# A change to a kernel

A Trainium2 kernel in raw Bass. Each change is traced through the code before it is run; then its result is given, and at the end why.

## The inputs

From the reference program:

~~~python
D_MODEL = 1024
BATCH = 1
SEQ = 512
DEPTH = 2
N_MIXERS = 2
N_GLA_LAYERS = (DEPTH + 1) // 2
N_SWA_LAYERS = DEPTH // 2
GLA_HEADS = 4
GLA_DK = D_MODEL // 2
GLA_DV = D_MODEL
GLA_HK = GLA_DK // GLA_HEADS
GLA_HV = GLA_DV // GLA_HEADS
GLA_GATE_RANK = 16
GLA_GATE_NORMALIZER = 16.0
GLA_CHUNK = 64
GLA_IN = 2 * GLA_DK + 2 * GLA_DV + GLA_GATE_RANK
SWA_HEAD_DIM = 64
SWA_Q_HEADS = D_MODEL // SWA_HEAD_DIM
SWA_GROUP = 8
SWA_KV_HEADS = SWA_Q_HEADS // SWA_GROUP
SWA_WINDOW = 128
SWA_BLOCK = SWA_WINDOW
SWA_IN = (SWA_Q_HEADS + 2 * SWA_KV_HEADS) * SWA_HEAD_DIM
D_FF = 4 * D_MODEL
NORM_EPS = 1e-6
POOL_WINDOWS = (2, 4, 8, 16)
POOL_GROUP = D_MODEL // 8
POOL_WIDTH = POOL_GROUP * len(POOL_WINDOWS)
SSM_D_INNER = D_MODEL
SSM_HEAD_DIM = 64
SSM_HEADS = SSM_D_INNER // SSM_HEAD_DIM
SSM_GROUPS = 2
SSM_STATE = 128
SSM_CONV = 4
SSM_CHUNK = 128
SSM_CONV_DIM = SSM_D_INNER + 2 * SSM_GROUPS * SSM_STATE
EVEN_IN = POOL_WIDTH + SSM_D_INNER + SSM_CONV_DIM + SSM_HEADS
def setup_inputs(seed=0):
    out = dict(first_inputs(seed))
    for name, value in second_inputs(seed + 1).items():
        if name != "x":
            out[name + "_2"] = value
    return out
def setup_inputs(seed=0):
    import zlib
    import numpy as np
    out = dict(_drawn_inputs(seed))
    spreads = {}
    factors = {'gla_b_gate_up': 8.0,
     'swa_sinks': 7.274,
     'pool_scale_2': 3.714,
     'conv_b_2': 8.0,
     'd_skip_2': 8.0,
     'ssm_norm_w_2': 4.522,
     'q_norm_w_2': 8.0,
     'kv_norm_w_2': 5.023,
     'fgate_b_2': 29.944}
    for name, (base, spread) in spreads.items():
        noise = np.random.default_rng([zlib.crc32(name.encode()), seed]).standard_normal(out[name].shape)
        drawn = base * np.exp(spread * noise) if base else spread * noise
        out[name] = __import__('jax').numpy.asarray(drawn.astype(out[name].dtype))
    for name, factor in factors.items():
        out[name] = (out[name] * factor).astype(out[name].dtype)
    return out
~~~

## The kernel

This version passes the check below. Parts that the changes do not touch are left out, as marked.

~~~python
import itertools
from contextlib import ExitStack
from dataclasses import dataclass
import numpy as np
import concourse.bass as bass
from concourse import mybir
F32 = mybir.dt.float32
F32R = mybir.dt.float32r
U32 = mybir.dt.uint32
BF16 = mybir.dt.bfloat16
ALU = mybir.AluOpType
ACT = mybir.ActivationFunctionType
AX = mybir.AxisListType.X
P = 128
T = 512
NT = 4
D = 1024
# ... lines 18 to 24 left out
C_ID, C_PW, C_TRIB, C_TRI, C_ONE, C_NEGM, C_SWA = 0, 128, 144, 272, 400, 528, 656
NCONST = 912
V_MIXPRE, V_MLPPRE, V_BQ, V_BK, V_PSC, V_CW, V_CB, V_SN, V_QN, V_KN = 0, 16, 32, 40, 42, 46, 94, 106, 114, 118
NV = 120
# ... lines 29 to 61 left out
        self.sem, self.n, self.at = sem, 0, {}
    def tick(self, *key, by=1):
        self.n += by
        if key:
            self.at[key] = self.n
        return by
# ... lines 68 to 72 left out
    def wait_ge(self, sig, *key):
        value = sig.n if not key else sig.at[key] if self.counted else sig.at.get(key, 0)
        if self.passed.get(sig, 0) < value:
            self.passed[sig] = value
            self.e.wait_ge(sig.sem, value)
# ... lines 78 to 83 left out
def program(nc, d, out):
    with ExitStack() as ctx:
# ... lines 86 to 89 left out
        def sb(name, shape, dt=F32):
            n = int(np.prod(shape[1:])) * 4
            t = at(name, base[0], shape, dt)
            base[0] += (n + 31) // 32 * 32
            return t
# ... lines 95 to 98 left out
        AH = sb("AH", [P, 8, T], F32R)
        al_off = base[0]
        AL = sb("AL", [P, 8, T], F32R)
        WH = sb("WH", [P, NS, RW], F32R)
        WL = sb("WL", [P, NS, RW], F32R)
        WS = sb("WS", [P, NS, RW])
        CK = sb("CK", [P, NCONST])
        VC = sb("VC", [P, NV])
        ROWS = sb("ROWS", [P, NR_])
        ST = sb("ST", [P, 256])
# ... lines 109 to 115 stand in the diff
        gb_end = base[0]
        X = sb("X", [P, NT, D])
        y_off = base[0]
        Y = sb("Y", [P, NT, D])
        tb_off = base[0]
        TB = sb("TB", [P, 2, D])
        assert base[0] <= end, base[0] - end
        PS = [ctx.enter_context(nc.psum_tensor(f"PS{i}", [P, 512], F32)) for i in range(8)]
# ... lines 124 to 134 left out
        TRI = CK[:, C_TRI:C_TRI + P]
        ONES = CK[:, C_ONE:C_ONE + P]
        NEGM = CK[:, C_NEGM:C_NEGM + P]
# ... lines 138 to 164 left out
        eXS = take("XS", [P, NT, D])
        eBC = take("BC", [P, 4, T])
        eBT = take("BT", [P, NT, 256])
        eCV = take("CV", [P, 4, T])
        eCB = take("CB", [P, 2, NT, P])
# ... lines 170 to 175 left out
        eAR = take("AR", [96, T], F32R)
        take = region("eg_", gb_off, gb_end)
        eACC0 = take("ACC0", [P, NT, T])
        eDF = take("DF", [P, 2, T])
        eACC1 = TB[:, :, :].rearrange("p a (b n) -> p (a b) n", b=2)
        eST = JUNK[:, :].rearrange("p (g n) -> p g n", g=2)
        eL = at("e_L", ah_off, [P, 3, NT, P])
        eM = at("e_M", ah_off + 3 * NT * P * 4, [P, 3, NT, P])
# ... lines 184 to 200 left out
        mm = Sig(ctx.enter_context(nc.semaphore("matmul_done")))
        sc = Sig(ctx.enter_context(nc.semaphore("scalar_done")))
        ve = Sig(ctx.enter_context(nc.semaphore("vector_done")))
        po = Sig(ctx.enter_context(nc.semaphore("pool_done")))
# ... lines 205 to 207 left out
        ld = {n: Sig(ctx.enter_context(nc.semaphore("ld_" + n))) for n in (
# ... lines 209 to 212 left out
        BA, BB = [0, 1, 2, 3], [4, 5, 6, 7]
        AHL = [(AH[:, k, :], AL[:, k, :]) for k in range(8)]
# ... lines 215 to 217 left out
        def cols(w, c0, n):
            return lambda kc: [(0, n, w[kc * P:(kc + 1) * P, c0:c0 + n])]
# ... lines 220 to 223 left out
        def stc(k, t):
            return ST[:, 96 + 4 * k + t:97 + 4 * k + t]
# ... lines 226 to 259 left out
        def weight_lo(e, w, i):
# ... lines 261 to 270 left out
        def weight_steps(put, e, w, name, nk, k0=0):
            for kc in range(k0, nk):
                put(e, w, first[name] + kc + NS)
                yield kc
        def gemm(e, w, name, kind, src, nk, xs, banks, ready, held, mw=P, head=None, tail=0, one_bank=False):
# ... lines 276 to 279 left out
            def one(kc, m, weight, x, cs=slice(0, T), start=False, stop=False):
                s, n, b = (i0 + kc) % NS, width(i0 + kc), banks[m]
                if kind == "F":
                    return e.matmul(PS[b][0:mw, cs], weight[:, s, m * mw:(m + 1) * mw], x[:, cs], start=start, stop=stop,
                                    skip_group_check=head is not None)
                c = m * n if one_bank else 0
                return e.matmul(PS[b][:, c:c + n], x[:, m * P:(m + 1) * P], weight[:, s, 0:n], start=start, stop=stop,
                                skip_group_check=head is not None or one_bank)
# ... lines 288 to 338 left out
                        q.then_inc(mm.sem, mm.tick("done", name, m))
# ... lines 340 to 354 left out
                        q.then_inc(mm.sem, mm.tick("done", name, m))
# ... lines 356 to 359 left out
        def narrow(e, w, name, src, b, xs, ready, held):
            if name not in first:
                first[name] = i = len(stream)
                rows = src[:, :].rearrange("(k p) c -> p k c", p=P)
# ... lines 364 to 376 left out
            q.then_inc(mm.sem, mm.tick("done", name, 0))
            mm.name("used", i)
        def run(steps):
            for _ in steps:
                pass
# ... lines 382 to 425 left out
        def feats(name):
            return lambda kc, half, rest=True: [(ve, "feat", name, half, kc) if rest else (sc, "feat", name, half, kc // 2)]
# ... lines 428 to 441 left out
        def pe_rms_close(e, w, name, wsrc, nk, xs, ready, held, evict="sum", head=None):
# ... lines 443 to 687 left out
                        e.activation(HH[:, j, :], HT[:, k, :], ACT.Square).then_inc(sc.sem, sc.tick("square", name, half, j))
# ... lines 689 to 835 left out
        def g_slot_free(h, k):
            j = g_slot(h, k)
            for h0 in range(h - 1, -1, -1):
                for k0 in range(3):
                    if g_slot(h0, k0) == j:
                        return [(po, "qdec", h0), (ve, "kinv", h0), (ve, "kend", h0)][k0]
            return (ve, "vecs")
# ... lines 843 to 866 stand in the diff
                held[gA[h]] = (ve, "q", h)
            narrow(e, w, "gla.r", gw, gB[0], AHL, feats("n0"), held)
            held[gB[0]] = (ve, "rank")
            def gate_in(t):
                b = gA[t]
# ... lines 872 to 878 left out
            for kc in gemm(e, w, "gla.k", "F", cols(gw, 512, 512), 8, AHL, gC, feats("n0"), held):
# ... lines 880 to 884 left out
            def decays(h):
# ... lines 886 to 888 left out
                w.wait_ge(ld["const"], 0)
# ... lines 890 to 934 left out
            def outputs(t):
                k = t % 2
                for h in range(4):
# ... lines 938 to 941 left out
                    q = e.matmul(PS[b][:, oc], gAT[:, k, h, :], Y[:, t, h * 256:(h + 1) * 256], start=True, stop=t == 0,
                                 skip_group_check=True)
                    if t:
                        w.wait_ge(ve, "state", t - 1, 3)
                        q = e.matmul(PS[b][:, oc], gQX[:, h, t, 0:P], gS[:, h, :], start=False, stop=True,
                                     skip_group_check=True)
# ... lines 948 to 975 left out
        def act_gla(e, w):
# ... lines 977 to 999 left out
            e.activation(MB[:, 2 * P:3 * P], IDENT, ACT.Copy).then_inc(sc.sem, sc.tick("masks"))
# ... lines 1001 to 1009 left out
            for kc in weight_steps(weight_hi, e, w, "gla.k", 8):
# ... lines 1011 to 1014 left out
                elif kc == 5:
                    for t in range(NT):
                        w.wait_ge(sc, "abs", t)
                        e.activation(gLN[:, t, :], gLN[:, t, :], ACT.Exp, scale=-1.0).then_inc(sc.sem, sc.tick("exp", t))
                elif kc == 6:
                    for t in range(NT):
                        w.wait_ge(sc, "exp", t)
                        e.activation(gLN[:, t, :], gLN[:, t, :], ACT.Ln, bias=1.0).then_inc(sc.sem, sc.tick("ln", t))
            for h in range(4):
                w.wait_ge(mm, "done", "gla.k", h)
                e.activation(gK[:, h, :], PS[gC[h]][:, :], ACT.Copy).then_inc(sc.sem, sc.tick("k", h))
            def decays(h):
# ... lines 1027 to 1029 left out
                e.activation(gE[j[0]], PS[b][:, :], ACT.Exp, scale=1.0 / 16).then_inc(sc.sem, sc.tick("dec", h))
                w.wait_ge(*g_slot_free(h, 1))
                e.activation(gE[j[1]], PS[b][:, :], ACT.Exp, scale=-1.0 / 16).then_inc(sc.sem, sc.tick("inv", h))
                w.wait_ge(ve, "last", h)
                e.activation(gBL[:, 1, h, :], gBL[:, 0, h, :], ACT.Exp, scale=1.0 / 16).then_inc(sc.sem, sc.tick("chunkdec", h))
                w.wait_ge(ve, "tocome", h)
                e.activation(gE[j[2]], gE[j[2]], ACT.Exp, scale=1.0 / 16).then_inc(sc.sem, sc.tick("end", h))
# ... lines 1037 to 1039 left out
            def values(cg, banks):
                for t in range(NT):
                    w.wait_ge(mm, "done", f"gla.v{cg}", t)
                    e.activation(Y[:, t, cg * 512:(cg + 1) * 512], PS[banks[t]][:, :], ACT.Copy).then_inc(
# ... lines 1044 to 1047 left out
            def squares(t):
                w.wait_ge(mm, "gout", t)
                for h in range(4):
                    w.wait_ge(sc)
                    e.activation(JUNK[:, 0:256], PS[gOUT[h]][:, (h % 2) * 256:(h % 2) * 256 + 256], ACT.Square,
                                 accum_out=ST[:, 80 + h:81 + h]).then_inc(sc.sem, sc.tick("gsq", t))
# ... lines 1054 to 1057 left out
            for kc in weight_steps(weight_hi, e, w, "gla.g0", 7):
                if kc in (2, 6):
                    squares(kc // 4)
# ... lines 1061 to 1063 left out
            for kc in weight_steps(weight_hi, e, w, "gla.g1", 6):
                if kc in (2, 5):
                    squares(2 + kc // 4)
            for t in range(NT):
                gate(t, 1)
            run(weight_steps(weight_hi, e, w, "gla.g1", 8, 6))
            act_feat(e, w, "gla.o", 0, gD, None, [(mm, "done", "gla.g1", 3)])
# ... lines 1071 to 1078 stand in the diff
            dve_norm_mid(e, w, "n0", 0)
            w.wait_ge(ve, "sq1")
            e.tensor_scalar(stc(2, 1), stc(0, 1), 1.0 / D, 1e-6, ALU.mult, ALU.add).then_inc(ve.sem, ve.tick("ms1"))
            w.wait_ge(sc, "sq", "n0", 1)
            w.wait_ge(ve, "ms1")
            e.scalar_tensor_tensor(stc(6, 1), stc(5, 1), 1.0 / D, stc(2, 1), ALU.mult, ALU.add).then_inc(
# ... lines 1085 to 1090 stand in the diff
                dve_norm_out(e, w, "n0", t)
            dve_feat(e, w, "n0", 0, BA, V_MIXPRE, [], range(2, 4))
            dve_feat(e, w, "n0", 1, BA, V_MIXPRE, [])
            e.tensor_tensor(PAIR[:, :], CK[0:96, C_ID:C_ID + 16], CK[0:96, C_ID + 32:C_ID + 48], ALU.add).then_inc(
                ve.sem, ve.tick("pair"))
            w.wait_ge(ld["rows"], 0)
# ... lines 1097 to 1119 left out
            for h in range(4):
# ... lines 1121 to 1141 left out
                e.tensor_tensor(ka, gKX[:, h, :, 64:128], dec[:, :, 1:2].broadcast_to((P, NT, 64)), ALU.mult).then_inc(
# ... lines 1143 to 1281 left out
        def pe_attention(e, w, A, held, steps):
            n, name = A.n, A.name
            for u in steps:
# ... lines 1285 to 1318 left out
                if 0 <= v < n:
# ... lines 1320 to 1329 left out
                    for i in range(0, H, per):
                        for kb in range(nk):
                            for par in range(2):
                                o = PS[b][64 * par:64 * par + 64, (c + i) * P:(c + i + per) * P]
                                q = e.matmul(o.rearrange("p (h n) -> p h n", h=per), G.v(2 * (c + i) + par, kb),
                                             p4[par][:, i:i + per, kb, :], start=kb == 0, stop=kb == nk - 1,
                                             skip_group_check=True)
# ... lines 1337 to 1339 left out
        def act_attention(e, w, A, steps):
            n, name = A.n, A.name
            for u in steps:
                G = A.ends(u - 4)
# ... lines 1344 to 1361 left out
                if u < n:
                    G, c, H = A.pairs[u]
                    W, gs, b = G.W, G.i % 3, A.sb + 2 * (u % 2)
                    for par in range(2):
# ... lines 1366 to 1369 left out
                        for i in range(H):
                            h = 2 * (c + i) + par
                            e.activation(S[:, i * W:(i + 1) * W], PS[b + par][:, i * W:(i + 1) * W], ACT.Exp,
                                         bias=SM[:, gs, 1, h:h + 1], scale=G.scale,
                                         accum_out=SM[:, gs, 2, h:h + 1]).then_inc(sc.sem, sc.tick("exp", name, u, par))
# ... lines 1375 to 1377 left out
        def dve_attention(e, w, A, steps):
            n, name = A.n, A.name
            for u in steps:
# ... lines 1381 to 1422 left out
                G = A.ends(u - 4)
# ... lines 1424 to 1477 left out
        def act_swa(e, w):
            act_feat(e, w, "mlp0", 1, BA, V_MIXPRE + 8, [])
            w.wait_ge(ve, "vecs")
            def q_out(g, ms=range(4)):
                for m in ms:
                    c = 4 * g + m
                    w.wait_ge(mm, "done", f"swa.q{g}", m)
                    for z in range(2):
                        r = slice(64 * z, 64 * z + 64)
                        e.activation(sQ[r, 2 * c + z, :], PS[(BB, BA)[g][m]][r, :], ACT.Identity,
                                     bias=VC[r, V_BQ + c:V_BQ + c + 1]).then_inc(sc.sem, sc.tick("swa.q", c))
# ... lines 1489 to 1551 left out
        def act_log1p(e, w, name, z, t1, u, ln):
# ... lines 1553 to 1555 left out
            e.activation(t1, t1, ACT.Exp, scale=-1.0).then_inc(sc.sem, sc.tick(name, "exp"))
# ... lines 1557 to 1572 left out
        ew = d["even_w_in_2"][0]
        eA, eB = BB, BA
        eX0 = eA[1:] + eA[:1]
        DTF = [eDT[:, j, :] for j in range(10)]
        DT = [a.rearrange("p (t e) -> p t e", t=NT) for a in DTF]
        U = TB[:, :, :].rearrange("p a (b n) -> p (a b) n", b=2)
        ACC = [eACC0, eACC1]
        EXS = [(ePH[:, k, :], ePL[:, k, :]) for k in range(4)] + AHL
        CONV_PART = ["ev.x0", "ev.x1", "ev.bc"]
        def conv_bank(c):
            return (eX0, eB, eB)[c // 4][c % 4]
        def heads(ap):
            return ap.rearrange("p (e v) -> p e v", v=64)
        def per_head(j, t, g):
            return DT[j][:, t, 8 * g:8 * g + 8].rearrange("p (e o) -> p e o", o=1).broadcast_to((P, 8, 64))
        def xe_buf(t, g):
# ... lines 1589 to 1594 stand in the diff
            run(gemm(e, w, "ev.u", "T", cols(ew, 0, 512), 8, AHL, eA, feats("mlp1"), held,
                     head=lambda: pe_feat(e, w, "mlp1", x_tile, lambda t: (ve, "x", "mlp1", t), 1, BA, held)))
            for t in range(NT):
                held[eA[t]] = (ve, "u", t)
            def pool_mean(g):
                b, gs = eA[g], slice(g * P, (g + 1) * P)
                w.wait_ge(*held[b])
                w.wait_ge(ld["bands"], 0)
# ... lines 1603 to 1609 left out
            def pool_mix(g):
                b = eA[g]
                w.wait_ge(ve, "mean", g)
                e.matmul(PS[b][:, :], ePW[:, g, :], eDF[:, g % 2, :], start=True, stop=True).then_inc(
                    mm.sem, mm.tick("mix", g))
# ... lines 1615 to 1667 left out
            def xs_tokens(c):
# ... lines 1669 to 1673 left out
                q.then_inc(mm.sem, mm.tick("xs", c))
# ... lines 1675 to 1687 left out
            def decay_rows():
                b = eA[3]
                w.wait_ge(*held[b])
                w.wait_ge(ve, "acs")
                for t in range(NT):
                    q = e.transpose(PS[b][0:16, t * P:(t + 1) * P], DT[2][:, t, :], IDENT)
                q.then_inc(mm.sem, mm.tick("rows"))
                held[b] = (ve, "rows")
            def products(g):
                b = eA[g]
                w.wait_ge(*held[b])
                w.wait_ge(sc, "silu", 11)
                for t in range(NT):
# ... lines 1701 to 1715 stand in the diff
                w.wait_ge(ve, "bt", 1)
                w.wait_ge(po, "xe", g, t)
                e.matmul(PS[b][:, :], eBT[:, t, g * P:(g + 1) * P], xe_buf(t, g), start=True, stop=True).then_inc(
                    mm.sem, mm.tick("state_in", g, t))
                held[b] = (ve, "st", g, t)
            def state_out(t, g):
# ... lines 1722 to 1764 stand in the diff
                                  held, BB, BA):
                if kc == 3:
                    ssm_feat(0)
                    ssm_feat(1)
            pe_feat(e, w, "ev.out", x_tile, lambda t: (ve, "x", "ev.out", t), 0, BA, held)
        def act_even(e, w):
            w.wait_ge(mm, "done", "mlp1.1", 3)
            load(e, "bands", (eBAND[:, :, :].rearrange("p a b -> p (a b)"), d["k_band"]),
                 (ePW[:, :, :], d["pool_w_2"][0].rearrange("g c d -> c g d")))
            act_feat(e, w, "mlp1", 1, BA, None, [])
            run(weight_steps(weight_hi, e, w, "ev.u", 8))
            def pool_mix(g):
                w.wait_ge(mm, "mix", g)
                e.activation(ePH[:, g, :], PS[eA[g]][:, :], ACT.Copy, scale=vcol(V_PSC + g)).then_inc(
                    sc.sem, sc.tick("mix", g))
# ... lines 1780 to 1783 left out
            def taps(c):
# ... lines 1785 to 1787 left out
                elif c < 8:
                    w.wait_ge(mm, "xs", c - 4)
                e.activation(eCV[:, c % 4, :], PS[conv_bank(c)][:, :], ACT.Identity, bias=vcol(V_CB + c),
                             scale=vcol(V_CW + 36 + c)).then_inc(sc.sem, sc.tick("tap", c))
            def silu(c):
                acc = eCV[:, c % 4, :]
                w.wait_ge(ve, "conv", c)
                e.activation(eBC[:, c - 8, :] if c >= 8 else acc, acc, ACT.Silu).then_inc(sc.sem, sc.tick("silu", c))
# ... lines 1796 to 1799 left out
            e.activation(eAR[:, :], CK[0:96, 0:T], ACT.Copy, scale=0.0).then_inc(sc.sem, sc.tick("rows0"))
            for kc in weight_steps(weight_hi, e, w, "ev.x0", 8):
# ... lines 1802 to 1809 left out
                elif kc == 3:
                    act_log1p(e, w, "softplus", DTF[0], DTF[1], DTF[2], DTF[4])
                    e.activation(ST[:, 140:156], ROWS[:, R_ALOG:R_ALOG + 16], ACT.Exp).then_inc(sc.sem, sc.tick("a"))
                elif kc == 7:
                    w.wait_ge(ve, "acs")
                    e.activation(DTF[3], DTF[2], ACT.Exp).then_inc(sc.sem, sc.tick("e3"))
                    w.wait_ge(ve, "tocome")
                    e.activation(DTF[4], DTF[4], ACT.Exp).then_inc(sc.sem, sc.tick("e4"))
                    w.wait_ge(ve, "total")
                    e.activation(DTF[5], DTF[5], ACT.Exp).then_inc(sc.sem, sc.tick("e5"))
            for g in range(2):
                for kc in weight_steps(weight_hi, e, w, ("ev.x1", "ev.z0")[g], 8):
# ... lines 1822 to 1824 left out
                        silu(4 * g + kc - 1)
            def z_cols(cg, banks):
                for t in range(NT):
                    w.wait_ge(mm, "done", f"ev.z{cg}", t)
                    w.wait_ge(ve, "x", "mlp1", t)
# ... lines 1830 to 1864 stand in the diff
                        act_feat(e, w, "ssm", half, eB, V_SN, [(mm, "y", 15)])
# ... lines 1866 to 1873 stand in the diff
                e.tensor_copy(U[:, t, :], PS[eA[t]][:, :]).then_inc(ve.sem, ve.tick("u", t))
            def pool_mean(g):
                w.wait_ge(mm, "mean", g)
                if g > 1:
                    w.wait_ge(mm, "mix", g - 2)
                e.tensor_copy(eDF[:, g % 2, :], PS[eA[g]][:, :]).then_inc(ve.sem, ve.tick("mean", g))
            def pool_mix(g):
                w.wait_ge(sc, "mix", g)
                e.scalar_tensor_tensor(ePL[:, g, :], PS[eA[g]][:, :], vcol(V_PSC + g), ePH[:, g, :].bitcast(F32), ALU.mult,
                                       ALU.subtract).then_inc(ve.sem, ve.tick("mix", g))
# ... lines 1884 to 1898 left out
            w.wait_ge(mm, "done", "ev.dt", 0)
            e.tensor_copy(eAT[:, :], PS[eA[0]][0:48, :]).then_inc(ve.sem, ve.tick("dtrow"))
# ... lines 1901 to 1913 left out
            for g in range(2):
                w.wait_ge(mm, "bt", g)
                e.tensor_copy(eBT[:, :, g * P:(g + 1) * P], PS[eB[1 + g]][:, :].rearrange("p (t n) -> p t n", t=NT)).then_inc(
                    ve.sem, ve.tick("bt", g))
            w.wait_ge(mm, "acs")
            e.tensor_copy(DTF[2], PS[eB[3]][:, 0:64]).then_inc(ve.sem, ve.tick("acs"))
            w.wait_ge(ve, "acs")
            e.tensor_tensor(DTF[4], PS[eB[3]][:, 64:128], DTF[2], ALU.subtract).then_inc(ve.sem, ve.tick("tocome"))
            e.tensor_copy(DTF[5], PS[eB[3]][:, 64:128]).then_inc(ve.sem, ve.tick("total"))
            e.tensor_scalar(DTF[6], DTF[2], -1.0, None, ALU.mult).then_inc(ve.sem, ve.tick("na"))
            def xs_tokens(c):
                g, cs, p4 = c // 4, slice(c * P, (c + 1) * P), PS[conv_bank(c)][:, :].rearrange("p (t e v) -> p t e v", t=NT, v=64)
                def pair(ap):
                    return ap.rearrange("p t (e v) -> p t e v", v=64)
                dt = DT[0][:, :, 2 * c:2 * c + 2].rearrange("p t (e o) -> p t e o", o=1).broadcast_to((P, NT, 2, 64))
                dsk = ROWS[:, R_DSK + 2 * c:R_DSK + 2 * c + 2].rearrange("p (o e i) -> p o e i", o=1, i=1).broadcast_to(
                    (P, NT, 2, 64))
                w.wait_ge(mm, "xs", c)
                e.tensor_tensor(pair(eXS[:, :, cs]), p4, dt, ALU.mult).then_inc(ve.sem, ve.tick("xs", c))
                e.tensor_tensor(pair(ACC[g][:, :, (c % 4) * P:(c % 4 + 1) * P]), p4, dsk, ALU.mult).then_inc(
                    ve.sem, ve.tick("skip", c))
            for g in range(2):
                for m in range(4):
                    taps(4 * g + m)
                for m in range(4):
                    xs_tokens(4 * g + m)
# ... lines 1940 to 1952 stand in the diff
                w.wait_ge(mm, "done", "ev.z1", 3)
                if t > 1:
                    w.wait_ge(ve, "acc", g, t - 1)
                e.tensor_tensor(heads(eTM[:, g, :]), heads(PS[eA[1]][:, :]), per_head(3, t, g), ALU.mult).then_inc(
                    ve.sem, ve.tick("scaled", g, t))
                w.wait_ge(ve, "scaled", g, t)
                w.wait_ge(ve, "skip", 4 * g + 3)
                e.tensor_tensor(ACC[g][:, t, :], ACC[g][:, t, :], eTM[:, g, :], ALU.add).then_inc(
                    ve.sem, ve.tick("acc", g, t))
            def add(g, t):
                w.wait_ge(mm, "y", 8 * g + 7)
                w.wait_ge(*acc_in(g, t))
                e.tensor_tensor(ACC[g][:, t, :], PS[eB[t]][:, :], ACC[g][:, t, :], ALU.add).then_inc(
                    ve.sem, ve.tick("y", g, t))
            def gate(t):
                w.wait_ge(ve, "y", 1, t)
# ... lines 1969 to 1990 stand in the diff
            add(1, 0)
            gate(0)
            add(1, 1)
            gate(1)
            add(1, 2)
            add(1, 3)
            for t in range(NT):
                w.wait_ge(sc, "ysq", 1, t)
                e.tensor_scalar(stc(2, t), stc(0, t), 1.0 / D, 1e-6, ALU.mult, ALU.add).then_inc(ve.sem, ve.tick())
                w.wait_ge(ve)
                e.scalar_tensor_tensor(stc(3, t), stc(1, t), 1.0 / D, stc(2, t), ALU.mult, ALU.add).then_inc(
                    ve.sem, ve.tick("yms", t))
                w.wait_ge(po, "yrstd", t)
                e.tensor_scalar(Y[:, t, :], Y[:, t, :], stc(4, t), None, ALU.mult).then_inc(ve.sem, ve.tick("yn", t))
            for half in range(2):
                dve_feat(e, w, "ssm", half, eB, V_SN, [(mm, "y", 15)])
            dve_ln_close(e, w, "ev.out", BB, BA, ALPHA, GB[:, 0, :], GB[:, 1, :], (ld["ln_mix0"], 0),
                         [(mm, "done", "ev.out.1", 3)])
        def pool_even(e, w):
            for part in ("ev.u", "ev.bc"):
                run(weight_steps(weight_lo, e, w, part, 8))
            run(weight_steps(weight_lo, e, w, "ev.dt", 1))
            for part in ("ev.x0", "ev.x1", "ev.z0"):
                run(weight_steps(weight_lo, e, w, part, 8))
            def decayed(t, g):
                w.wait_ge(ve, "xs", 4 * g + 3)
                w.wait_ge(sc, "e4")
# ... lines 2018 to 2031 stand in the diff
                w.wait_ge(sc, "z", t, g)
# ... lines 2033 to 2043 stand in the diff
                w.wait_ge(ve, "yms", t)
                e.tensor_tensor(stc(4, t), stc(3, t), CK[:, C_PW:C_PW + 1], ALU.pow).then_inc(po.sem, po.tick("yrstd", t))
            pool_ln_close(e, w, "ev.out", 12)
        ow, wuq, wukv = d["odd_w_in_2"][0], d["w_uq_2"][0], d["w_ukv_2"][0]
        oB1, oB2 = BA, BB
# ... lines 2049 to 2051 left out
        KR = TB[0:96, 1, 0:512]
        KT = TB[0:96, 0, 512:1024]
        COS, SIN, PERM = oROPE[:, 0:T], oROPE[:, T:2 * T], oROPE[:, 2 * T:2 * T + P]
        S5 = [ST[:, 160 + 32 * j:192 + 32 * j] for j in range(3)]
        def causal_group(fox, t):
# ... lines 2057 to 2060 left out
            def gate(e, w, o, h):
                w.wait_ge(ve, "frow")
                e.matmul(o, PAIR[:, h:h + 1].broadcast_to((96, P)), oFR[:, 0:W], start=False, stop=False,
                         skip_group_check=True)
            def mla_score(e, w, o, h, first):
                w.wait_ge(ve, "mk", 3)
                w.wait_ge(ld["key_rope"], 0)
# ... lines 2068 to 2077 left out
        def pe_odd(e, w, held):
# ... lines 2079 to 2093 left out
            def rotate(x, n, b, *key):
                if held.get(b):
                    w.wait_ge(*held[b])
                w.wait_ge(ld["rope"], 0)
# ... lines 2098 to 2341 left out
            pe_feat(e, w, "mlp1", x_tile, lambda t: (ve, "x", "mlp1", t), 0, BA, held)
# ... lines 2343 to 2430 left out
def kernel(**inputs):
# ... lines 2432 to 2442 left out
    vecs = [inputs["ln_mix_pre"], inputs["ln_mlp_pre"], bi[:1024], k0, k0, k1, k1, inputs["pool_scale_2"],
            inputs["conv_w_2"], inputs["conv_b_2"], inputs["ssm_norm_w_2"], inputs["q_norm_w_2"],
            inputs["kv_norm_w_2"]]
    rows = [inputs["gla_b_gate_up"], inputs["gla_g_norm"], bi[1152:1280], inputs["swa_sinks"], inputs["dt_bias_2"],
# ... lines 2447 to 2456 left out
~~~

## The check

Each version is built for the chip and then run in the instruction-level simulator with its race detector on. The run must end, and the outputs must be finite and agree with the reference within bounds. A version can fail by a data race, a semaphore race, a deadlock, NaN or inf, wrong values, a read of memory that it has not written, or a refusal by the build. The simulator fills memory that was never written with NaN and refuses most reads of bytes that still belong to an earlier tile.

## Change 1, to the kernel above

~~~diff
--- before.py
+++ after.py
@@ -109,7 +109,7 @@
         JUNK = sb("JUNK", [P, D])
         SM = sb("SM", [P, 3, 4, 8])
         NSINK = sb("NSINK", [P, 16])
-        MB = sb("MB", [P, 7 * P], BF16)
+        MB = sb("MB", [P, 3 * P], BF16)
         PAIR = sb("PAIR", [96, 16], F32R)
         gb_off = base[0]
         GB = sb("GB", [P, 3, D])
@@ -843,24 +843,24 @@
         def pe_gla(e, w, held):
             def first_half():
                 for t in range(2):
+                    w.wait_ge(ld["ident"], 0)
                     w.wait_ge(ve, "hn", "n0", t)
                     for j in range(4):
-                        if held.get(BA[j]):
-                            w.wait_ge(*held[BA[j]])
                         for c in range(2):
                             q = e.transpose(PS[BA[j]][:, (2 * c + t) * P:(2 * c + t + 1) * P], y_tile(t, 2 * j + c), IDENT)
                         if t:
                             q.then_inc(mm.sem, mm.tick("feat", "n0", 0, j))
                             held[BA[j]] = (ve, "feat", "n0", 0, 2 * j + 1)
+                    if t == 0:
+                        w.wait_ge(ld["vecs"], 0)
+                        e.transpose(PS[BB[0]][:, 0:NV], TB[0:NV, 0, 0:P], CK[0:NV, C_ID:C_ID + NV]).then_inc(
+                            mm.sem, mm.tick("vecs"))
+                        held[BB[0]] = (ve, "vecs")
             def second_half():
                 pe_feat(e, w, "n0", y_tile, lambda t: (ve, "hn", "n0", t), 1, BA, held)
             w.wait_ge(po, "rank0")
             for _ in range(14):
                 e.matmul(PS[7][:, :], gRK[:, 0:P], gRK[:, :], start=True, stop=True)
-            w.wait_ge(ld["vecs"], 0)
-            w.wait_ge(ld["ident"], 0)
-            e.transpose(PS[0][:, 0:NV], TB[0:NV, 0, 0:P], CK[0:NV, C_ID:C_ID + NV]).then_inc(mm.sem, mm.tick("vecs"))
-            held[0] = (ve, "vecs")
             first_half()
             run(gemm(e, w, "gla.q", "F", cols(gw, 0, 512), 8, AHL, gA, feats("n0"), held, head=second_half))
             for h in range(4):
@@ -1071,8 +1071,6 @@
             act_rms_close(e, w, "gla.out", 8, None, V_MLPPRE, True, [(mm, "done", "gla.out.1", 3)],
                           head=lambda: act_feat(e, w, "gla.o", 1, gD, None, []))
         def dve_gla(e, w):
-            w.wait_ge(mm, "vecs")
-            e.tensor_copy(VC[:, :], PS[0][:, 0:NV]).then_inc(ve.sem, ve.tick("vecs"))
             w.wait_ge(ld["x1"], 0)
             e.scalar_tensor_tensor(Y[:, 2, 0:512], X[:, 1, 0:512], 1.0, X[:, 1, 0:512], ALU.mult, ALU.mult,
                                    accum_out=stc(0, 1)).then_inc(ve.sem, ve.tick("sq1"))
@@ -1085,6 +1083,8 @@
                 ve.sem, ve.tick("ms", "n0", 1))
             for t in range(2):
                 dve_norm_out(e, w, "n0", t)
+            w.wait_ge(mm, "vecs")
+            e.tensor_copy(VC[:, :], PS[BB[0]][:, 0:NV]).then_inc(ve.sem, ve.tick("vecs"))
             dve_feat(e, w, "n0", 0, BA, V_MIXPRE, [], range(2))
             for t in range(2, 4):
                 dve_norm_mid(e, w, "n0", t)
@@ -1589,6 +1589,13 @@
             return eCV[:, t, :] if g == 0 else eXE[:, t, :]
         def even_ready(kc, half):
             return [(ve, "mix", kc)] if kc < 4 else [(ve, "feat", "ssm", half, kc - 4)]
+        def l_buf(u):
+            return eDF[:, u, :].rearrange("p (t n) -> p t n", t=NT) if u < 2 else eL[:, u % 3, :, :]
+        def m_buf(u):
+            return l_buf(u) if u < 2 else eM[:, u % 3, :, :]
+        def st_buf(g, t):
+            return eST[:, (g + t) % 2, :]
+        STATE = {2: (1, 0), 4: (2, 0), 6: (3, 0), 8: (0, 1), 10: (1, 1), 12: (2, 1), 14: (3, 1)}
         def acc_in(g, t):
             return (ve, "acc", g, t) if t else (ve, "skip", 4 * g + 3)
         def pe_even(e, w, held):
@@ -1701,15 +1708,7 @@
                     ts = slice(t * P, (t + 1) * P)
                     q = e.matmul(PS[b][:, ts], eBC[:, g, ts], eBC[:, 2 + g, ts], start=True, stop=True)
                 q.then_inc(mm.sem, mm.tick("cb", g))
-                held[b] = (sc, "cb", g)
-            for kc in gemm(e, w, "ev.z1", "T", cols(ew, 1024, 512), 8, AHL, eB, feats("mlp1"), held):
-                if kc == 1:
-                    decay_rows()
-                elif kc == 3:
-                    products(0)
-                    products(1)
-            for t in range(NT):
-                held[eB[t]] = (sc, "z", t, 1)
+                held[b] = (ve, "cb", g)
             def state_in(t, g):
                 b = eA[0]
                 w.wait_ge(*held[b])
@@ -1722,43 +1721,51 @@
                 b = eA[1]
                 w.wait_ge(*held[b])
                 w.wait_ge(ve, "st", g, t - 1)
-                e.matmul(PS[b][:, :], eBC[:, 2 + g, t * P:(t + 1) * P], eST[:, g, :], start=True, stop=True).then_inc(
+                e.matmul(PS[b][:, :], eBC[:, 2 + g, t * P:(t + 1) * P], st_buf(g, t - 1), start=True, stop=True).then_inc(
                     mm.sem, mm.tick("state_out", g, t))
                 held[b] = (ve, "scaled", g, t)
-            for u in range(18):
-                g = u // 8
-                if u < 16 and u % 8 == 0:
-                    state_in(0, g)
-                elif u < 16 and u % 8 in (1, 3):
-                    state_out(u % 8 // 2 + 1, g)
-                    state_in(u % 8 // 2 + 1, g)
-                elif u < 16 and u % 8 == 5:
-                    state_out(3, g)
+            def seg(u):
+                b = eA[2 + u % 2]
+                w.wait_ge(*held[b])
+                w.wait_ge(ve, "rows")
+                w.wait_ge(ve, "pair")
+                e.matmul(PS[b][:, :], PAIR[:, u:u + 1].broadcast_to((96, P)), eAR[:, :], start=True, stop=True).then_inc(
+                    mm.sem, mm.tick("seg", u))
+                held[b] = (sc, "l", u)
+            for kc in gemm(e, w, "ev.z1", "T", cols(ew, 1024, 512), 8, AHL, eB, feats("mlp1"), held, tail=2):
+                if kc == 1:
+                    decay_rows()
+                elif kc == 3:
+                    products(0)
+                    products(1)
+                elif kc == 4:
+                    seg(0)
+                    seg(1)
+                elif kc == 5:
+                    state_in(0, 0)
+            for t in range(NT):
+                held[eB[t]] = (sc, "z", t, 1)
+            for u in range(2, 18):
                 if u < 16:
-                    b = eA[2 + u % 2]
-                    w.wait_ge(*held[b])
-                    w.wait_ge(ve, "rows")
-                    w.wait_ge(ve, "negm")
-                    w.wait_ge(sc, "masks")
-                    w.wait_ge(ve, "pair")
-                    e.matmul(PS[b][:, :], PAIR[:, u:u + 1].broadcast_to((96, P)), eAR[:, :], start=True, stop=False,
-                             skip_group_check=True)
-                    e.matmul(PS[b][:, :], MB[:, 2 * P:3 * P], MB[:, 3 * P:7 * P], start=False, stop=True,
-                             skip_group_check=True).then_inc(mm.sem, mm.tick("seg", u))
-                    held[b] = (sc, "l", u)
+                    seg(u)
+                if u in STATE:
+                    t, g = STATE[u]
+                    if t:
+                        state_out(t, g)
+                    if t < 3:
+                        state_in(t, g)
                 v = u - 2
-                if v >= 0:
-                    w.wait_ge(ve, "m", v)
-                    w.wait_ge(ve, "xs", 3 + 4 * (v // 8))
+                w.wait_ge(ve, "m", v)
+                w.wait_ge(ve, "xs", 3 + 4 * (v // 8))
+                for t in range(NT):
+                    if v % 8 == 0:
+                        w.wait_ge(*held[eB[t]])
+                    q = e.matmul(PS[eB[t]][:, (v % 8) * 64:(v % 8) * 64 + 64], m_buf(v)[:, t, :],
+                                 eXS[:, t, v * 64:v * 64 + 64], start=True, stop=True)
+                q.then_inc(mm.sem, mm.tick("y", v))
+                if v % 8 == 7:
                     for t in range(NT):
-                        if v % 8 == 0:
-                            w.wait_ge(*held[eB[t]])
-                        q = e.matmul(PS[eB[t]][:, (v % 8) * 64:(v % 8) * 64 + 64], eM[:, v % 3, t, :],
-                                     eXS[:, t, v * 64:v * 64 + 64], start=True, stop=True)
-                    q.then_inc(mm.sem, mm.tick("y", v))
-                    if v % 8 == 7:
-                        for t in range(NT):
-                            held[eB[t]] = (ve, "y", v // 8, t)
+                        held[eB[t]] = (ve, "y", v // 8, t)
             def ssm_feat(half):
                 pe_feat(e, w, "ssm", y_tile, lambda t: (ve, "yn", t), half, eB, held)
             for kc in pe_ln_close(e, w, "ev.out", lambda cg: cols(d["even_w_out_2"][0], cg * 512, 512), 12, EXS, even_ready,
@@ -1830,35 +1837,40 @@
                     e.activation(Y[:, t, cg * 512:(cg + 1) * 512], PS[banks[t]][:, :], ACT.Silu).then_inc(
                         sc.sem, sc.tick("z", t, cg))
             z_cols(0, eA)
-            for kc in weight_steps(weight_hi, e, w, "ev.z1", 8):
+            def decay(u):
+                w.wait_ge(mm, "seg", u)
+                w.wait_ge(ve, "na")
+                if u < 2:
+                    w.wait_ge(mm, "mix", 3)
+                else:
+                    w.wait_ge(mm, "done", "ev.z1", 3)
+                if u > 4:
+                    w.wait_ge(ve, "m", u - 3)
+                for t in range(NT):
+                    e.activation(l_buf(u)[:, t, :], PS[eA[2 + u % 2]][:, t * P:(t + 1) * P], ACT.Exp,
+                                 bias=DT[6][:, t, u:u + 1]).then_inc(sc.sem, sc.tick("l", u))
+            for kc in weight_steps(weight_hi, e, w, "ev.z1", 6):
                 if kc == 1:
                     w.wait_ge(mm, "rows")
                     w.wait_ge(sc, "rows0")
                     e.activation(eAR[0:16, :], PS[eA[3]][0:16, :], ACT.Copy).then_inc(sc.sem, sc.tick("rows"))
-                elif kc == 3:
-                    for g in range(2):
-                        w.wait_ge(mm, "cb", g)
-                        e.activation(eCB[:, g, :, :].rearrange("p t n -> p (t n)"), PS[eA[g]][:, :], ACT.Copy).then_inc(
-                            sc.sem, sc.tick("cb", g))
+                elif kc == 4:
+                    decay(0)
+                    decay(1)
             z_cols(1, eB)
-            def squares(g):
-                for t in range(NT):
-                    w.wait_ge(ve if g and t < 2 else po, "yz", g, t)
-                    w.wait_ge(sc)
-                    e.activation(GB[:, 2, 0:512], Y[:, t, g * T:(g + 1) * T], ACT.Square, accum_out=stc(g, t)).then_inc(
-                        sc.sem, sc.tick("ysq", g, t))
-            for u in range(18):
-                if u < 16:
-                    w.wait_ge(mm, "seg", u)
-                    w.wait_ge(ve, "na")
-                    w.wait_ge(mm, "done", "ev.z1", 3)
-                    if u > 2:
-                        w.wait_ge(ve, "m", u - 3)
-                    for t in range(NT):
-                        e.activation(eL[:, u % 3, t, :], PS[eA[2 + u % 2]][:, t * P:(t + 1) * P], ACT.Exp,
-                                     bias=DT[6][:, t, u:u + 1]).then_inc(sc.sem, sc.tick("l", u))
-                if u in (9, 17):
-                    squares(u // 16)
+            run(weight_steps(weight_hi, e, w, "ev.z1", 8, 6))
+            def square(g, t):
+                w.wait_ge(ve if g and t < 2 else po, "yz", g, t)
+                w.wait_ge(sc)
+                e.activation(GB[:, 2, 0:512], Y[:, t, g * T:(g + 1) * T], ACT.Square, accum_out=stc(g, t)).then_inc(
+                    sc.sem, sc.tick("ysq", g, t))
+            for u in range(2, 16):
+                decay(u)
+                if u > 12:
+                    square(0, u - 13)
+            square(0, 3)
+            for t in range(NT):
+                square(1, t)
             for kc in act_ln_close(e, w, "ev.out", 12, BA, [(mm, "done", "ev.out.1", 3)]):
                 if kc == 3:
                     for half in range(2):
@@ -1866,8 +1878,6 @@
                     w.wait_ge(ve, "yn", 3)
                     load(e, "ln_mix0", (GB[:, 0, :], row(d["ln_mix_g_2"][0], D)), (GB[:, 1, :], row(d["ln_mix_b_2"][0], D)))
         def dve_even(e, w):
-            for t in range(NT):
-                e.tensor_copy(MB[:, (3 + t) * P:(4 + t) * P], NEGM).then_inc(ve.sem, ve.tick("negm"))
             dve_feat(e, w, "mlp1", 1, BA, None, [])
             for t in range(NT):
                 w.wait_ge(mm, "done", "ev.u", t)
@@ -1940,13 +1950,20 @@
             w.wait_ge(sc, "rows")
             e.tensor_tensor(eAR[32:48, :], PS[eA[3]][0:16, :], eAR[0:16, :].bitcast(F32), ALU.subtract).then_inc(
                 ve.sem, ve.tick("rows"))
+            for g in range(2):
+                w.wait_ge(mm, "cb", g)
+                e.tensor_tensor(eCB[:, g, :, :], PS[eA[g]][:, :].rearrange("p (t n) -> p t n", t=NT),
+                                TRI.rearrange("p (o n) -> p o n", o=1).broadcast_to((P, NT, P)), ALU.mult).then_inc(
+                                    ve.sem, ve.tick("cb", g))
             def state_in(t, g):
                 w.wait_ge(mm, "state_in", g, t)
                 if t == 0:
-                    e.tensor_copy(eST[:, g, :], PS[eA[0]][:, :]).then_inc(ve.sem, ve.tick("st", g, t))
+                    if g:
+                        w.wait_ge(mm, "state_out", 0, 2)
+                    e.tensor_copy(st_buf(g, t), PS[eA[0]][:, :]).then_inc(ve.sem, ve.tick("st", g, t))
                 else:
                     w.wait_ge(po, "stdec", g, t)
-                    e.tensor_tensor(eST[:, g, :], PS[eA[0]][:, :], eST[:, g, :], ALU.add).then_inc(
+                    e.tensor_tensor(st_buf(g, t), PS[eA[0]][:, :], st_buf(g, t), ALU.add).then_inc(
                         ve.sem, ve.tick("st", g, t))
             def state_out(t, g):
                 w.wait_ge(mm, "state_out", g, t)
@@ -1969,22 +1986,24 @@
                 w.wait_ge(sc, "z", t, 1)
                 e.tensor_tensor(Y[:, t, T:2 * T], Y[:, t, T:2 * T], ACC[1][:, t, :], ALU.mult).then_inc(
                     ve.sem, ve.tick("yz", 1, t))
-            for u in range(18):
-                g = u // 8
-                if u < 16 and u % 8 == 0:
-                    state_in(0, g)
-                elif u < 16 and u % 8 in (1, 3):
-                    state_out(u % 8 // 2 + 1, g)
-                    state_in(u % 8 // 2 + 1, g)
-                elif u < 16 and u % 8 == 5:
-                    state_out(3, g)
-                if u < 16:
-                    w.wait_ge(sc, "l", u)
-                    w.wait_ge(sc, "cb", g)
-                    if u > 2:
-                        w.wait_ge(mm, "y", u - 3)
-                    e.tensor_tensor(eM[:, u % 3, :, :], eL[:, u % 3, :, :], eCB[:, g, :, :], ALU.mult).then_inc(
-                        ve.sem, ve.tick("m", u))
+            def decayed(u):
+                w.wait_ge(sc, "l", u)
+                w.wait_ge(ve, "cb", u // 8)
+                if u > 4:
+                    w.wait_ge(mm, "y", u - 3)
+                e.scalar_tensor_tensor(m_buf(u), l_buf(u), 1.0, eCB[:, u // 8, :, :], ALU.min, ALU.mult).then_inc(
+                    ve.sem, ve.tick("m", u))
+            state_in(0, 0)
+            decayed(0)
+            decayed(1)
+            for u in range(2, 16):
+                if u in STATE:
+                    t, g = STATE[u]
+                    if t:
+                        state_out(t, g)
+                    if t < 3:
+                        state_in(t, g)
+                decayed(u)
                 if u == 9:
                     for t in range(NT):
                         add(0, t)
@@ -2018,14 +2037,18 @@
                 w.wait_ge(mm, "xs", 7)
                 e.tensor_tensor(heads(xe_buf(t, g)), heads(eXS[:, t, g * T:(g + 1) * T]), per_head(4, t, g), ALU.mult).then_inc(
                     po.sem, po.tick("xe", g, t))
-            for kc in weight_steps(weight_lo, e, w, "ev.z1", 8):
+            for kc in weight_steps(weight_lo, e, w, "ev.z1", 6):
                 if kc in (0, 2):
                     for t in range(3):
                         decayed(t, kc // 2)
             def decay_state(t, g):
-                w.wait_ge(mm, "state_out", g, t)
                 w.wait_ge(ve, "st", g, t - 1)
-                e.tensor_tensor(heads(eST[:, g, :]), heads(eST[:, g, :]), per_head(5, t, g), ALU.mult).then_inc(
+                w.wait_ge(sc, "e5")
+                if t == 2:
+                    w.wait_ge(mm, "state_out", g, 1)
+                elif g:
+                    w.wait_ge(mm, "state_out", 0, 3)
+                e.tensor_tensor(heads(st_buf(g, t)), heads(st_buf(g, t - 1)), per_head(5, t, g), ALU.mult).then_inc(
                     po.sem, po.tick("stdec", g, t))
             def gate(g, t):
                 w.wait_ge(ve, "y", g, t)
@@ -2033,11 +2056,13 @@
                 gs = slice(g * T, (g + 1) * T)
                 e.tensor_tensor(Y[:, t, gs], Y[:, t, gs], ACC[g][:, t, :], ALU.mult).then_inc(po.sem, po.tick("yz", g, t))
             decay_state(1, 0)
+            run(weight_steps(weight_lo, e, w, "ev.z1", 8, 6))
             decay_state(2, 0)
             decay_state(1, 1)
-            for t in range(NT):
+            decay_state(2, 1)
+            for t in range(NT):
+                w.wait_ge(ve, "m", 11 + t)
                 gate(0, t)
-            decay_state(2, 1)
             gate(1, 2)
             gate(1, 3)
             for t in range(NT):
~~~

### Trace

1. Hunks in order.
 - `MB` shrinks from 7P to 3P columns.
 - `pe_gla`: the vector transpose moves from PS[0] to PS[BB[0]] = PS[4], after the t=0 transposes. The held checks on BA are dropped.
 - `dve_gla`: the `VC` copy moves after the two `dve_norm_out` calls.
 - New `l_buf`, `m_buf`, `st_buf`, `STATE`.
 - `pe_even`: `cb` is held by DVE, `seg` loses the mask matmul, and seg 0/1 and state_in(0,0) move into the z1 gemm (`tail=2`).
 - `act_even`: `decay`, split weight steps, separate squares.
 - `dve_even`: negm copies removed, `eCB` gets a TRI multiply, min/mult replaces mult, states are rotated.
 - `pool_even`: split weight steps, out-of-place `decay_state`, reordered gates.

2. `MB` size. Visible users are `MB[:, 2 * P:3 * P]` (ScalarE, "masks") and the removed negm copy and mask matmul at 3P to 7P. Columns 0 to 2P are inside the new size. Lines of the odd attention that might read past 3P are left out, so that stays open. SBUF only shrinks.

3. Vector transpose. PE: 14 matmuls into PS[7], wait ident, wait hn 0, 8 transposes into banks 0..3, wait `ld["vecs"]`, transpose into PS[4], tick "vecs". Can it block? DVE runs both `dve_norm_out` calls before waiting on mm "vecs", and PE needs only hn 0 first, so no cycle. The shape is [120,128] to [128,120] with a 120×120 identity, which is legal. Bank 4 is guarded by `held[BB[0]] = (ve, "vecs")`. BA had only the held[0] entry, now gone with its cause.

4. Who reads `VC` first? `dve_feat(e, w, "n0", 0, ...)` directly follows the copy on VectorE. The Trainium skill's VectorE page says that queue order does not make a same-engine read-after-write safe, so a wait is needed. `e.scalar_tensor_tensor(ePL..., ePH)` in `pool_mix` shows the low part waiting for the ScalarE high part. If ScalarE's feature waits on (ve, "vecs"), the DVE read is ordered through it. Formerly the copy was VectorE's first instruction, so PE's wait on hn 0 put it ahead of the feature tick; now only an explicit ScalarE wait does so. Those lines (977 to 999, `act_feat`) are left out. `act_swa` does state `w.wait_ge(ve, "vecs")`, and `g_slot_free` also names it. This remains the least visible point. The slots that reuse TB fall back to (ve, "vecs"), which still follows the transpose's read.

5. Deadlock inside z1? `weight_steps` puts kc+NS, so it runs ahead of PE. ScalarE at kc 1 copies rows; at kc 4 it waits for seg 0 and 1. PE issues both at its kc 4, after `wait_ge(ve, "rows")`. DVE's rows needs sc "rows" from kc 1. seg(0) uses bank eA[2] = 6, held by z0's eviction; seg(1) uses eA[3] = 7, held by (ve, "rows"), which itself waited for ScalarE's read. No cycle. At kc 5 PE issues state_in(0,0) on eA[0], held by (ve, "cb", 0). DVE does cb after rows, and the PE products come at kc 3. "xe" comes from Pool at kc 0. This closes too.

6. Weight steps 6 and 7: with `tail=2` their use comes in the bank-by-bank tail. ScalarE stops at 6, evicts z1, then puts 6 and 7. Pool stops at 6, does decay_state(1,0), which needs only st(0,0) and e5, then resumes. st(0,0) depends on PE's kc 5, not on puts 6 or 7. The gemm's inner lines are left out, but the split matches the tail.

7. `l_buf` for u=0,1 is `eDF[:, u]`. The last readers are mix matmuls 2 and 3, and `decay` waits for (mm, "mix", 3). m is written in place, elementwise, and read by y(0), y(1). Who overwrites it? GB has 3072 floats: ACC0 takes 0..2047 and DF[0] 2048..2559, which is exactly `GB[:, 2, 0:512]`, the square's scratch. square(0,0) comes after decay(13), which waits for m 10, and m 10 waited for y 7. So y(0) is done.

8. eL/eM slots: u=2,3,4 take slots 2,0,1 for the first time; u=5 waits for m 2 (ScalarE) and y 2 (DVE); u=15 waits for m 12 and y 12. The `u > 4` thresholds fit. eL plus eM end at 12 KiB of AH's 16 KiB; u≥2 waits for z1 done 3 before AH is overwritten.

9. State buffers, index (g+t)%2. Group 0: 0,1,0; group 1: 1,0,1.
 - decay_state(1,0) reads 0, writes 1.
 - decay_state(2,0) overwrites 0, which state_out(1,0) read: `w.wait_ge(mm, "state_out", g, 1)`.
 - DVE state_in(0,1) overwrites 1, read by state_out(2,0): waits for ("state_out", 0, 2). Pool's read of 1 is covered by st(0,2), which waited for stdec.
 - decay_state(1,1) overwrites 0, read by state_out(3,0): waits for ("state_out", 0, 3).
 - decay_state(2,1) overwrites 1, read by state_out(1,1): the t==2 wait.
 
 All reuse is closed.

10. Main loop. u=2: PE seg(2) waits l 0, state_out(1,0) waits st(0,0), state_in(1,0) waits st(0,0), then y(0) waits m 0, which DVE made before its u=2. u=8: STATE (0,1), state_in only; y(6). u=14: state_out(3,1), y(12). u=16,17: y 14, 15. DVE decayed(u) needs y(u-3), issued at PE iteration u-1, and seg(u), issued first at iteration u. No circular wait.

11. Pool gates: gate(0,t) waits for m 11+t. ScalarE's square(0,0) sits after decay(13), and m 11 needs l 11 and y 8. square(0,2) after decay(15) needs m 13. square(0,3) needs m 14. All their l inputs are already issued. DVE's state_in(2,1) at u=12 needs stdec(1,2), which Pool issues before any gate. It closes.

12. Arithmetic. `eCB` is [B token j, C token i], valid for j ≤ i. TRI's name and its likely use as the stationary of the cumulative sum give ones for k ≤ i, the same half; its construction is left out. Valid entries have exponent ≤ 0 apart from rounding, so min 1 changes nothing there. In the other half the exponent is positive and may exceed fp32's range: min(inf, 1) = 1, times 0 = 0. No 0·inf forms in DVE's order min, then mult. An inf may however stand in eL; outputs stay finite, though a strict per-instruction finiteness test would object.

13. Operands: DVE reads of PSUM have one PSUM input (cb, state, scaled). Pool touches only SBUF. The seg matmul is a single start/stop group over the full bank, so no accumulation bits are left behind. In the TRI multiply the PSUM input and the SBUF broadcast are [128,4,128].

14. Weighing. No fault is found in the printed lines. Three residual risks rest on unseen lines: ScalarE's wait on "vecs" before its first `VC` read, a late reader of `MB` beyond 3P, and an intermediate inf. The riskiest new access is the square's scratch over `eDF[:, 0]`, closed by `w.wait_ge(ve, "m", u - 3)` together with DVE's wait for y(u-3). The forecast is that the version should pass.

Verdict before the run: it passes the check (chance of passing: 75 in 100).

### Result

The version produced NaN or inf.

~~~text
NonfiniteError: dt.float32@PS6_set:[[512, 128], [1, 128]]_acted has 2344 nonfinite elements, 14.306640625%
~~~

## Trying a fix

Step 12 found this fault. PS6 is `eA[2]`, read for even `u`; the 2344 nonfinite values (14.3%) lie in one 128 by 128 `ACT.Exp` result. DVE's `ALU.min` comes too late. The exponent itself must be capped at 0; ScalarE can do so without the mask matmul.

~~~diff
--- before.py
+++ after.py
@@ -1848,6 +1848,8 @@
                     w.wait_ge(ve, "m", u - 3)
                 for t in range(NT):
-                    e.activation(l_buf(u)[:, t, :], PS[eA[2 + u % 2]][:, t * P:(t + 1) * P], ACT.Exp,
-                                 bias=DT[6][:, t, u:u + 1]).then_inc(sc.sem, sc.tick("l", u))
+                    e.activation(l_buf(u)[:, t, :], PS[eA[2 + u % 2]][:, t * P:(t + 1) * P], ACT.Relu,
+                                 bias=DT[2][:, t, u:u + 1], scale=-1.0).then_inc(sc.sem, sc.tick())
+                w.wait_ge(sc)
+                e.activation(l_buf(u), l_buf(u), ACT.Exp, scale=-1.0).then_inc(sc.sem, sc.tick("l", u))
             for kc in weight_steps(weight_hi, e, w, "ev.z1", 6):
                 if kc == 1:
~~~

`DT[6]` is minus `DT[2]`, so Relu gives max(0, -x) and Exp with scale -1 gives exp(min(x, 0)), at most 1. The causal half keeps its values and TRI zeroes the other. `w.wait_ge(sc)` orders the in-place pass, and "l" still follows every PSUM read. Open risks are TRI's orientation, Relu's first printed use, a left-out rewrite of `DT[2]`, and the early read of `VC` or late read of `MB` from the trace. Chance of passing: 80 in 100.

The patched version passed the check.

The pass confirms that capping the exponent before `ACT.Exp` cures the overflow; the patched version was not run on a chip. It also bears out TRI's orientation and finds nothing against `DT[2]`, `VC` or the narrow `MB`. The change keeps its dropped mask matmul but gives up the direct exponential from PSUM: each head now takes four Relu passes, a wait and one Exp. `ALU.min` with 1.0 is left redundant.

## Why change 1 failed

The rule is the check's failure by NaN or inf, and the message shows how it is applied here: a nonfinite element in the `ACT.Exp` result ends the run, even if a later instruction would remove it. Before the change, the second of the two matmuls that led to the "seg" tick added `NEGM` into PSUM through `MB[:, 3 * P:7 * P]`, so the exponent of each forbidden pair was already pushed down when `ACT.Exp` read it.

On a chip the inf would likely become min(inf, 1) = 1, then 1 · 0 = 0, so the result would be right and only the checker objects (not run). This follows from the code's arithmetic.

The trace in hindsight. Step 12 reached the place and described it rightly, but let "outputs stay finite" outweigh the inf, though the check lists NaN or inf as a failure. It did not bound how large the exponent gets. The `ALU.min` with 1.0 in `decayed` shows that unmasked values above 1 were expected.

Step 14 then listed the intermediate inf among risks that rest on unseen lines, although both the removed mask matmul and the bare `ACT.Exp` are printed. Its sentence that no fault is found in the printed lines, and its forecast of a pass, are therefore false.

Step 2 treated `MB` as a size question and did not ask what its columns 3P to 7P did to the values. Its open point about a late reader past 3P, and step 4's worry about `VC`, are not borne out: the patched version keeps both of those parts of the change and passes.

Step 13 gives a false reason when it says that the single start/stop group of `seg` leaves no accumulation bits behind. The Trainium skill's PSUM page says that a matmul sets the bits of the columns that it writes, and that marking the last matmul of a group clears none. This did no harm between the `seg` matmuls, since each one has `start=True` and so clears the bits before it writes.

To carry over. When a mask moves from before an exponential to after it, bound the exponent in the masked half. A later min and multiply by zero do not satisfy a checker that tests the `ACT.Exp` result itself for inf.
